# Two-layer modulated trunk of gated causal convolutions with post layer norms

A Trainium2 kernel in Tile, and a series of changes to it. Each change is traced through the code, then its result is given.

The kernel runs a 31-tap gated convolution layer and then a 3-tap gated layer over 2048 tokens, each closed by an output projection, a residual and a layer norm. TensorE computes the input projections as seven-part Strassen-style products of operands split into high and low float32r halves, accumulating mainly in four `mm` banks. VectorE, ScalarE and GpSimd run convolution taps, splits and norms as small steps that `tick` places between products. Tiles come from tagged slots such as `u` (56), `uf` (6) and `acc` (3), while `h_dram`, `z_dram`, `acc_dram`, `cc_dram` and `x1_dram` carry intermediates through DRAM. Tile orders reads and writes of each tile, the helpers `load` and `flush` add queue order, and matmuls and transposes stay in program order.

## The inputs

The reference program's inputs, by name, type and shape:

~~~text
x: float32 [1, 2048, 1024]
c: float32 [1, 1024]
ada_w: float32 [2, 1024, 3072]
ada_b: float32 [2, 3072]
a_w_in: float32 [1, 1024, 3072]
a_b_in: float32 [1, 3072]
a_conv_w: float32 [1, 31, 1024]
a_conv_b: float32 [1, 1024]
a_ln_g: float32 [1, 1024]
a_ln_b: float32 [1, 1024]
a_w_out: float32 [1, 1024, 1024]
a_b_out: float32 [1, 1024]
b_w_in: float32 [1, 1024, 4096]
b_conv_w: float32 [1, 3, 1024]
b_w_out: float32 [1, 1024, 1024]
post_ln_g: float32 [2, 1024]
post_ln_b: float32 [2, 1024]
~~~

## The kernel

This version passes the check below.

~~~python
from collections import deque
from contextlib import ExitStack
import concourse.bass as bass
import concourse.tile as tile
from concourse import mybir
from concourse.masks import make_identity
from concourse._compat import with_exitstack
F32 = mybir.dt.float32
F32R = mybir.dt.float32r
AF = mybir.ActivationFunctionType
ALU = mybir.AluOpType
PSUM = bass.MemoryType.PSUM
DRAM = bass.MemoryType.DRAM
P = 128
D = 1024
S = 2048
K = D // P
KH = K // 2
T = 512
NT = T // P
NQ = S // T
KA = 31
KB = 3
HA = KA // 2
DEPTH = 2
ALPHA = (2.0 * DEPTH) ** 0.25
EPS = 1e-5
BOOST = 100000
BUFS = dict(u=56, raw=4, s=1, w=5, ta=8, hin=1, xk=2, xs=1, pt=1, acc=3, tv=2, uf=6)
BANKS = dict(mm=4, tp=2, conv=2)
RATE = dict(a=3.2, b=3.4, o=1)
LAG = 8
LEAD = 3
@with_exitstack
def hybrid_trunk(ctx, tc, x, c, ada_w, ada_b, a_w_in, a_b_in, a_conv_w, a_conv_b,
                 a_ln_g, a_ln_b, a_w_out, a_b_out, b_w_in, b_conv_w, b_w_out,
                 post_ln_g, post_ln_b, out):
    nc = tc.nc
    pool = lambda name, bufs=1, **kw: ctx.enter_context(tc.tile_pool(name=name, bufs=bufs, **kw))
    const = pool("const")
    dram = pool("dram", space=DRAM)
    sb = pool("sb")
    psum = pool("psum", space=PSUM)
    def st(tag, shape, name, dtype=F32):
        return sb.tile(shape, dtype, tag=tag, bufs=BUFS[tag], name=name)
    def bank(tag, name):
        return psum.tile([P, T], F32, tag=tag, bufs=BANKS[tag], name=name)
    chains = {}
    def load(dst, src, chain="w"):
        with ExitStack() as order:
            for key in {"w", chain}:
                if key in chains:
                    order.enter_context(tc.issue_after(chains[key]))
            chains[chain] = nc.sync.dma_start(dst, src).ins
    def store(dst, src):
        nc.sync.dma_start(dst, src)
    late = []
    def store_late(dst, src, then=None):
        late.append((dst, src, then))
    def flush(after=None):
        with ExitStack() as order:
            if after is not None:
                order.enter_context(tc.issue_after(after.ins))
            for dst, src, _ in late:
                nc.scalar.dma_start(dst, src)
        for *_, then in late:
            if then is not None:
                then()
        late.clear()
    urgent = lambda: tc.high_priority(offset=BOOST)
    def matmul(*args, **kw):
        return tc.keep_in_program_order(nc.tensor.matmul(*args, **kw))
    def transpose(*args):
        return tc.keep_in_program_order(nc.tensor.transpose(*args))
    clock = [0]
    waiting = []
    def defer(ticks, job):
        waiting.append((clock[0] + ticks, job))
    due_taps = [0.0]
    def tick(taps, *gens):
        clock[0] += 1
        due_taps[0] += taps
        conv_steps(int(due_taps[0]))
        due_taps[0] -= int(due_taps[0])
        for gen in gens:
            next(gen, None)
        due = [job for at, job in waiting if at <= clock[0]]
        waiting[:] = [w for w in waiting if w[0] > clock[0]]
        for job in due:
            job()
    ident = const.tile([P, P], F32, name="ident")
    make_identity(nc, ident)
    ones = const.tile([P, P], F32, name="ones")
    nc.vector.memset(ones, 1.0)
    mhalf = const.tile([P, 1], F32, name="mhalf")
    nc.gpsimd.memset(mhalf, -0.5)
    half_col = const.tile([P, 1], F32, name="half_col")
    nc.vector.memset(half_col, 0.5)
    col = {}
    cols = lambda v: v.rearrange("(j p) -> j p", p=P)
    first = [("c", cols(c[0]), K),
             ("ada_b0", cols(ada_b[0]), 3 * K)]
    second = [("ada_b1", cols(ada_b[1]), 3 * K),
              ("b_in", cols(a_b_in[0]), 3 * K),
              ("conv_b", cols(a_conv_b[0]), K),
              ("ln_g", cols(a_ln_g[0]), K),
              ("ln_b", cols(a_ln_b[0]), K),
              ("post_g", cols(post_ln_g[0]), K),
              ("post_b", cols(post_ln_b[0]), K),
              ("wb", b_conv_w[0].rearrange("k (j p) -> (k j) p", p=P), KB * K)]
    wa = a_conv_w[0].rearrange("k (j p) -> (k j) p", p=P)
    half = KA * K // 2
    def place_columns(ct, g):
        o = 0
        for key, ap, m in g:
            col[key] = ct[:, o:o + m]
            o += m
    rows_in = {}
    def load_rows(gi, g):
        rt = st("acc", [P, P], f"rt{gi}")
        o = 0
        for key, ap, m in g:
            load(rt[o:o + m, :], ap)
            o += m
        return rt
    def load_columns(gi, g, ct=None):
        n = sum(r[2] for r in g)
        rt = rows_in.pop(gi) if gi in rows_in else load_rows(gi, g)
        pt = bank("conv", f"ptc{gi}")
        transpose(pt[:, :n], rt[:n, :], ident[:n, :n])
        if ct is None:
            ct = const.tile([P, n], F32, name=f"cols{gi}")
        nc.vector.tensor_copy(ct, pt[:, :n])
        place_columns(ct, g)
    second_columns = const.tile([P, sum(r[2] for r in second)], F32, name="second_columns")
    place_columns(second_columns, second)
    load_columns(0, first)
    cond = const.tile([P, K], F32, name="cond")
    nc.scalar.activation(cond, col["c"], AF.Silu)
    w1 = const.tile([P, KA, K], F32, name="w1")
    w2 = const.tile([P, HA + 1, K], F32, name="w2")
    taps_1 = [("wa0", wa[:half], half)]
    taps_2 = [("wa1", wa[half:], KA * K - half)]
    def tap_tables():
        flat = w1.rearrange("p k e -> p (k e)")
        load_columns(2, taps_1, flat[:, :half])
        load_columns(3, taps_2, flat[:, half:])
        nc.vector.tensor_copy(w2[:, 0], w1[:, 0])
        nc.vector.tensor_tensor(w2[:, 1:], w1[:, 2::2], w1[:, 1::2], op=ALU.add)
    dt_ = lambda shape, name: dram.tile(shape, F32, name=name)
    h_dram = [dt_([P, 2, HA + S // 2], f"h_dram{e}") for e in range(K)]
    z_dram = dt_([NQ, K, P, T], "z_dram")
    acc_dram = dt_([NQ, K, P, T], "acc_dram")
    cc_dram = dt_([NQ, K, P, T], "cc_dram")
    x1_dram = dt_([NQ, NT, P, D], "x1_dram")
    gb_dram = dt_([2, P, T], "gb_dram")
    w_dram = [dt_([2, K, P, 2, T], f"w_dram{l}") for l in range(2)]
    zero = const.tile([P, 2, HA], F32, name="zero")
    nc.gpsimd.memset(zero, 0.0)
    def zero_window(e):
        with tc.issue_after(chains["w"]):
            store(h_dram[e][:, :, :HA], zero)
    quarters = lambda ap: ap.rearrange("(s m two) d -> s two m d", s=2, two=2)
    def rows_of(ap, q, t):
        return quarters(ap)[q // 2, q % 2][t * P:(t + 1) * P]
    def split(src, hi, lo, eng=None):
        nc.scalar.copy(hi, src)
        (eng or nc.gpsimd).tensor_tensor(lo, src, hi.bitcast(F32), op=ALU.subtract)
    def u_tile(src, name, eng=None):
        hi = st("u", [P, T], name + "h", F32R)
        lo = st("u", [P, T], name + "l", F32R)
        split(src, hi, lo, eng)
        return hi, lo
    UN = ("b11", "b21", "t1", "t2", "b22", "t3", "t4")
    def u_columns(xk, hf, k, su, bu, name):
        pt = bank("tp", f"ptx{name}{hf}_{k}")
        for t in range(NT):
            transpose(pt[:, t * P:(t + 1) * P], xk[:, t], ident)
        f = st("uf", [P, T], f"uf{name}{hf}_{k}")
        with urgent():
            nc.scalar.activation(f, pt, AF.Identity, scale=su(k), bias=bu(k))
        return f
    def u_block(src, sc, hf, k, su, bu, name, tag):
        xk = st(tag, [P, NT, P], f"xk{name}{hf}_{k}")
        load(xk, quarters(src)[sc, hf][:, k * P:(k + 1) * P]
             .rearrange("(t p) j -> p t j", p=P), "u")
        return u_columns(xk, hf, k, su, bu, name)
    def u_first(U, fs, name):
        with urgent():
            U["b11"].append(u_tile(fs[0], name + "b11"))
            U["b21"].append(u_tile(fs[1], name + "b21"))
    def u_second(U, f0, f1, name):
        (b11, b21), (b12, b22) = f0, f1
        tt = lambda o, a, b: nc.vector.tensor_tensor(o, a, b, op=ALU.subtract)
        with urgent():
            tt(b11, b12, b11)
            U["t1"].append(u_tile(b11, name + "t1", nc.vector))
            U["b22"].append(u_tile(b22, name + "b22"))
            tt(b11, b22, b11)
            U["t2"].append(u_tile(b11, name + "t2"))
            tt(b12, b22, b12)
            U["t3"].append(u_tile(b12, name + "t3"))
            t4 = st("uf", [P, T], f"{name}t4")
            tt(t4, b21, b11)
            U["t4"].append(u_tile(t4, name + "t4", nc.vector))
    def u_stages(U, f0s, f1s, name):
        tt = lambda o, a, b: nc.vector.tensor_tensor(o, a, b, op=ALU.subtract)
        pairs = [(*f0, *f1) for f0, f1 in zip(f0s, f1s)]
        t4s = []
        def add(key, i, src):
            U[key].append(u_tile(src, f"{name}{i}{key}", nc.vector))
        with urgent():
            for i, (b11, b21, b12, b22) in enumerate(pairs):
                tt(b11, b12, b11)
                add("t1", i, b11)
            for i, (b11, b21, b12, b22) in enumerate(pairs):
                tt(b11, b22, b11)
                add("t2", i, b11)
            for i, (b11, b21, b12, b22) in enumerate(pairs):
                tt(b12, b22, b12)
                t4s.append(st("uf", [P, T], f"{name}t4_{i}"))
                tt(t4s[i], b21, b11)
            for i, (b11, b21, b12, b22) in enumerate(pairs):
                add("b22", i, b22)
            for i, (b11, b21, b12, b22) in enumerate(pairs):
                add("t3", i, b12)
            for i, (b11, b21, b12, b22) in enumerate(pairs):
                add("t4", i, t4s[i])
    kept = {}
    PARTS = (1, 2, 5, 6, 3, 7, 4)
    class Pair:
        def __init__(self, w, key, c0, c1, sc, U, before, after):
            self.w, self.key, self.c0, self.c1, self.sc = w, key, c0, c1, sc
            self.U, self.before, self.after = U, before, after
            self.name = f"{key[0]}{key[1]}_{sc}"
            self.parts, self.t, self.banks = {}, {}, {}
            self.gen = None
            self.adds = (nc.gpsimd, nc.gpsimd)
            self.tags = dict(x="mm", y="mm", z="mm")
        def part(self, p):
            if self.gen is None:
                self.gen = self.make()
            while p not in self.parts:
                next(self.gen)
            return self.parts[p]
        def make(self):
            if self.key in kept:
                for n, p in enumerate(PARTS):
                    wt = st("w", [P, 2, KH, P], f"w{self.name}_{p}", F32R)
                    load(wt.bitcast(F32), kept[self.key][n])
                    self.parts[p] = wt
                    yield
                return
            keep = kept[self.key] = dt_([7, P, 2, KH, P], f"kept{self.name}")
            def blocks(j, c):
                raw = st("raw", [P, K, P], f"raw{self.name}_{j}")
                load(raw, self.w[:, c:c + P].rearrange("(k p) j -> p k j", p=P))
                raw = raw.rearrange("p (i b) j -> p b i j", b=2)
                return raw[:, 0], raw[:, 1]
            a11, a12 = blocks(0, self.c0)
            tt, tt2 = (eng.tensor_tensor for eng in self.adds)
            for n, p in enumerate(PARTS):
                if p == 5:
                    a21, a22 = blocks(1, self.c1)
                    s = st("s", [P, KH, P], f"s{self.name}")
                src = s if p in (5, 6, 3) else None
                if p == 1:
                    src = a11
                elif p == 2:
                    src = a12
                elif p == 5:
                    tt(s, a21, a22, op=ALU.add)
                elif p == 6:
                    tt(s, s, a11, op=ALU.subtract)
                elif p == 3:
                    tt2(s, a12, s, op=ALU.subtract)
                elif p == 7:
                    tt2(a11, a11, a21, op=ALU.subtract)
                    src = a11
                else:
                    src = a22
                wt = st("w", [P, 2, KH, P], f"w{self.name}_{p}", F32R)
                split(src, wt[:, 0], wt[:, 1])
                store_late(keep[n], wt.bitcast(F32))
                self.parts[p] = wt
                yield
        BANK = {1: "x", 6: "x", 7: "x", 4: "x", 2: "y", 5: "z", 3: "z"}
        BLOCK = {1: "b11", 2: "b21", 3: "b22", 4: "t4", 5: "t1", 6: "t2", 7: "t3"}
        def mm(self, p, i):
            b = self.BANK[p]
            if b not in self.banks:
                self.banks[b] = bank(self.tags[b], f"p{b}{self.name}")
            ps, wt = self.banks[b], self.part(p)
            uh, ul = self.U[self.BLOCK[p]][i]
            first = p in (1, 2, 5)
            start, stop = first and i == 0, i == KH - 1
            matmul(ps, wt[:, 0, i], uh, start=start, stop=False,
                             skip_group_check=not first)
            matmul(ps, wt[:, 0, i], ul, start=False, stop=False,
                             skip_group_check=not first)
            matmul(ps, wt[:, 1, i], uh, start=False, stop=stop,
                             skip_group_check=not first)
        def evacuate(self, p):
            t, bk = self.t, self.banks
            scale, bias0, bias1 = self.before
            def snap(key, b, scale, bias):
                t[key] = st("ta", [P, T], f"{key}{self.name}")
                if bias is None:
                    done = nc.scalar.copy(t[key], bk[b])
                else:
                    done = nc.scalar.activation(t[key], bk[b], AF.Identity, scale=scale, bias=bias)
                flush(done)
            def add(key, b, scale):
                if scale == 1.0:
                    nc.vector.tensor_tensor(t[key], bk[b], t[key], op=ALU.add)
                else:
                    nc.vector.scalar_tensor_tensor(out=t[key], in0=bk[b], scalar=scale, in1=t[key],
                                                   op0=ALU.mult, op1=ALU.add)
            with urgent():
                if p == 1:
                    snap("c11", "x", scale, bias0)
                elif p == 6:
                    snap("c12", "x", scale, bias0)
                elif p == 5:
                    snap("c22", "z", 1.0, bias1)
                elif p == 2:
                    add("c11", "y", scale)
                    self.after(self, "c11")
                elif p == 3:
                    add("c12", "z", scale)
                    self.after(self, "c12")
                elif p == 7:
                    add("c22", "x", 1.0)
                    self.after(self, "c22")
                else:
                    self.after(self, "c21")
    def product(pair, p, ks=range(KH)):
        for i in ks:
            pair.mm(p, i)
            if i == KH - 1:
                pair.evacuate(p)
    def order_of(n, first=0):
        seq = []
        for p in range(first, n - 3):
            seq += [(p, 3), (p + 1, 1), (p, 7), (p + 1, 2), (p + 1, 5), (p, 4), (p + 1, 6)]
        c, a, b = n - 3, n - 2, n - 1
        return seq + [(c, 3), (a, 1), (c, 7), (b, 1), (c, 4)] + [
            (a, 2), (b, 2), (a, 5), (a, 6), (a, 3), (b, 5), (b, 6), (b, 3),
            (a, 7), (b, 7), (a, 4), (b, 4)]
    mod0 = const.tile([P, KH, 2, 2], F32, name="mod0")
    su0 = lambda k: mod0[:, k // 2, 1, k % 2:k % 2 + 1]
    bu0 = lambda k: mod0[:, k // 2, 0, k % 2:k % 2 + 1]
    ab0 = const.tile([P, 2, K], F32, name="ab0")
    nc.vector.tensor_copy(ab0[:, 0], col["ada_b0"][:, :K])
    nc.vector.tensor_scalar(ab0[:, 1], col["ada_b0"][:, K:2 * K], 1.0, None, op0=ALU.add)
    def modulation_a(i):
        pm = bank("conv", f"pm{i}")
        raws = []
        last = st("raw", [P, 2, 2, 2 * P], f"adal{i}")
        for j in range(K):
            raw = last[:, j - 6] if j > 5 else st("u", [P, 2, 2 * P], f"adak{i}_{j}")
            load(raw, ada_w[0, j * P:(j + 1) * P, :2 * D].rearrange("p (m d) -> p m d", m=2)
                 [:, :, 2 * i * P:(2 * i + 2) * P])
            raws.append(raw)
        acc = raws[0]
        with urgent():
            nc.vector.tensor_scalar(acc, acc, cond[:, :1], None, op0=ALU.mult)
            for j in range(1, 4):
                nc.vector.scalar_tensor_tensor(out=acc, in0=raws[j], scalar=cond[:, j:j + 1],
                                               in1=acc, op0=ALU.mult, op1=ALU.add)
        for m in range(2):
            for b in range(2):
                o = m * 2 + b
                for j in range(4, K):
                    matmul(pm[:, o:o + 1], raws[j][:, m, b * P:(b + 1) * P],
                           cond[:, j:j + 1], start=(j == 4), stop=False)
                matmul(pm[:, o:o + 1], acc[:, m, b * P:(b + 1) * P], ones[:, :1],
                       start=False, stop=True)
        with urgent():
            for m in range(2):
                nc.vector.tensor_tensor(mod0[:, i, m], pm[:, 2 * m:2 * m + 2],
                                        ab0[:, m, 2 * i:2 * i + 2], op=ALU.add)
    sh1 = const.tile([P, K], F32, name="sh1")
    sc1 = const.tile([P, K], F32, name="sc1")
    post_sc = const.tile([P, K], F32, name="post_sc")
    post_sh = const.tile([P, K], F32, name="post_sh")
    def post_affine():
        nc.vector.tensor_tensor(post_sc, col["post_g"], sc1, op=ALU.mult)
        nc.vector.tensor_tensor(post_sh, col["post_b"], sc1, op=ALU.mult)
        nc.vector.tensor_tensor(post_sh, post_sh, sh1, op=ALU.add)
    def ada_sum(l, m, h, res):
        o = m * D + h * T
        acc = res[l, m, h] = st("uf", [P, T], f"ada{l}_{m}_{h}")
        for kk in range(0, K, 2):
            raw = st("raw", [P, 2, T], f"adaw{l}_{m}_{h}_{kk}")
            load(raw, ada_w[l, kk * P:(kk + 2) * P, o:o + T].rearrange("(j p) n -> p j n", p=P),
                 "back")
            for j in range(2):
                nc.scalar.activation(raw[:, j], raw[:, j], AF.Identity,
                                     scale=cond[:, kk + j:kk + j + 1])
            if kk == 0:
                nc.gpsimd.tensor_tensor(acc, raw[:, 0], raw[:, 1], op=ALU.add)
            else:
                for j in range(2):
                    nc.gpsimd.tensor_tensor(acc, acc, raw[:, j], op=ALU.add)
            yield
    def modulation_b(m, h, acc):
        mod = (sh1, sc1)[m]
        pm = bank("tp", f"pmb{m}_{h}")
        for j in range(4):
            matmul(pm[:, j:j + 1], acc[:, j * P:(j + 1) * P], ones[:, :1], start=True, stop=True)
        o = m * K + h * 4
        nc.vector.scalar_tensor_tensor(out=mod[:, h * 4:(h + 1) * 4], in0=pm[:, :4],
                                       scalar=float(m), in1=col["ada_b1"][:, o:o + 4],
                                       op0=ALU.add, op1=ALU.add)
    def fold_gate(l, h, w_out, acc, bias=None):
        sl = slice(h * T, (h + 1) * T)
        grow = st("uf", [P, T], f"grow{l}_{h}")
        load(grow, ada_b[l:l + 1, 2 * D + h * T:2 * D + (h + 1) * T].broadcast_to([P, T]), "back")
        pg = bank("tp", f"pg{l}_{h}")
        matmul(pg, ones, acc, start=True, stop=True)
        nc.vector.tensor_tensor(grow, pg, grow, op=ALU.add)
        nc.gpsimd.tensor_scalar(grow, grow, 1.0 / ALPHA, None, op0=ALU.mult)
        if bias is not None:
            row = st("uf", [P, T], f"gb{l}_{h}")
            load(row, bias[0:1, sl].broadcast_to([P, T]), "back")
            nc.gpsimd.tensor_tensor(row, row, grow, op=ALU.mult)
            store_late(gb_dram[h], row)
        for k in range(K):
            w = st("raw", [P, 2, T], f"wf{l}_{h}_{k}")
            load(w[:, 1], w_out[k * P:(k + 1) * P, sl], "back")
            nc.gpsimd.tensor_tensor(w[:, 1], w[:, 1], grow, op=ALU.mult)
            wr = w.bitcast(F32R)
            split(w[:, 1], wr[:, 0], wr[:, 1])
            store_late(w_dram[l][h, k], w)
            yield
    todo = deque()
    ready = {}
    stats = {}
    carry = const.tile([P, K], F32, name="carry")
    nc.gpsimd.memset(carry, 0.0)
    negb = const.tile([P, K], F32, name="negb")
    def conv_a(e, sc):
        R = HA + 1
        tiles = {}
        even = lambda r: tiles["h"][:, 0, r:r + T]
        odd = lambda r: tiles["h"][:, 1, r + 1:r + 1 + T]
        both = lambda r: tiles["xs"][:, r:r + T]
        name = f"{sc}_{e}"
        def mac(out, src, w, acc, op=ALU.add):
            nc.vector.scalar_tensor_tensor(out=tiles[out], in0=src, scalar=w, in1=tiles[acc],
                                           op0=ALU.mult, op1=op)
        def begin():
            h = tiles["h"] = st("hin", [P, 2, HA + T], f"h{name}")
            nc.sync.dma_start(h, h_dram[e][:, :, sc * T:sc * T + HA + T])
            a = tiles["a"] = bank("conv", f"pca{name}")
            b = tiles["b"] = bank("conv", f"pcb{name}")
            nc.scalar.activation(b, odd(0), AF.Identity, scale=w1[:, 1, e:e + 1])
            lead = tiles["lead"] = st("tv", [P, T], f"lead{name}")
            nc.scalar.activation(lead, even(0), AF.Identity, scale=w1[:, 0, e:e + 1])
            for r in range(1, LEAD):
                part = st("tv", [P, T], f"part{name}_{r}")
                nc.scalar.activation(part, even(r), AF.Identity, scale=w1[:, 2 * r, e:e + 1])
                nc.gpsimd.tensor_tensor(lead, lead, part, op=ALU.add)
            xs = tiles["xs"] = st("xs", [P, HA + T], f"xs{name}")
            nc.gpsimd.tensor_tensor(xs, h[:, 0], h[:, 1], op=ALU.add)
        def tap_e(r):
            mac("a", even(r), w1[:, 2 * r, e:e + 1], "lead" if r == LEAD else "a")
        def tap_o(r):
            mac("b", odd(r), w1[:, 2 * r + 1, e:e + 1], "b")
        def turn():
            pt = tiles["t"] = st("pt", [P, 1 + T], f"pt{name}")
            nc.gpsimd.tensor_copy(pt[:, :1], carry[:, e:e + 1])
            nc.scalar.copy(pt[:, 1:], tiles["b"])
            nc.gpsimd.tensor_copy(carry[:, e:e + 1], pt[:, T:])
        def out_even():
            y = tiles["y0"] = st("acc", [P, T], f"acc0{name}")
            nc.vector.scalar_tensor_tensor(out=y, in0=tiles["a"],
                                           scalar=col["conv_b"][:, e:e + 1],
                                           in1=tiles["t"][:, :T], op0=ALU.add, op1=ALU.add)
            given(y, 2 * sc)
        def both_less():
            nc.vector.scalar_tensor_tensor(out=tiles["a"], in0=tiles["a"],
                                           scalar=negb[:, e:e + 1], in1=tiles["t"][:, 1:],
                                           op0=ALU.add, op1=ALU.add)
            b = tiles["b"] = bank("conv", f"pcd{name}")
            nc.scalar.activation(b, both(R // 2), AF.Identity, scale=w2[:, R // 2, e:e + 1])
        def tap_s(r):
            if r < R // 2:
                mac("a", both(r), w2[:, r, e:e + 1], "a", ALU.subtract if r == 0 else ALU.add)
            else:
                mac("b", both(r), w2[:, r, e:e + 1], "b")
        def out_odd():
            y = st("acc", [P, T], f"acc1{name}")
            nc.scalar.copy(y, tiles["b"])
            nc.vector.tensor_tensor(y, tiles["a"], y, op=ALU.add)
            given(y, 2 * sc + 1)
        def given(y, q):
            store(acc_dram[q, e], y)
            defer(LAG, lambda: statistics(e, q, y))
        todo.append(begin)
        evens, odds = deque(range(LEAD, R)), deque(range(1, R - 1))
        order = [odds.popleft(), odds.popleft()]
        todo.extend(lambda r=r: tap_o(r) for r in order)
        while evens or odds:
            if evens:
                todo.append(lambda r=evens.popleft(): tap_e(r))
            if odds:
                todo.append(lambda r=odds.popleft(): tap_o(r))
        todo.insert(len(todo) - 1, turn)
        todo.append(out_even)
        todo.append(both_less)
        for r in range(R // 2):
            todo.append(lambda r=r: tap_s(r))
            if r:
                todo.append(lambda r=r: tap_s(R // 2 + r))
        todo.append(out_odd)
    emitted = [0] * NQ
    held = [False]
    def release():
        held[0] = False
    def statistics(e, q, acc):
        if held[0]:
            defer(1, lambda: statistics(e, q, acc))
            return
        emitted[q] += 1
        if q not in stats:
            stats[q] = const.tile([P, NT, K, 6], F32, tag="s6", bufs=3, name=f"s6{q}")
        pt = bank("tp", f"pl{q}_{e}")
        for t in range(NT):
            transpose(pt[:, t * P:(t + 1) * P], acc[:, t * P:(t + 1) * P], ident)
        with urgent():
            for t in range(NT):
                nc.vector.bn_stats(stats[q][:, t, e, :], pt[:, t * P:(t + 1) * P])
    def conv_steps(n):
        for _ in range(min(n, len(todo))):
            todo.popleft()()
    w_in_a, w_in_b = a_w_in[0], b_w_in[0]
    half_b = const.tile([P, 2, K], F32, name="half_b")
    windows = set()
    def after_ag(e, sc):
        def window(pair, key, hf):
            store_late(h_dram[e][:, hf, HA + sc * T:HA + (sc + 1) * T], pair.t[key],
                       lambda: windows.add((e, sc, hf)))
        def after(pair, key):
            t = pair.t
            hb = half_b[:, 1, e:e + 1]
            if key == "c22":
                flush(nc.scalar.activation(t["c22"], t["c22"], AF.Tanh, scale=0.5, bias=hb))
                nc.vector.scalar_tensor_tensor(out=t["c22"], in0=t["c22"], scalar=1.0, in1=t["c12"],
                                               op0=ALU.add, op1=ALU.mult)
                window(pair, "c22", 1)
            elif key == "c21":
                t["c21"] = st("ta", [P, T], f"c21{pair.name}")
                flush(nc.scalar.activation(t["c21"], pair.banks["x"], AF.Tanh, scale=0.5, bias=hb))
                nc.vector.scalar_tensor_tensor(out=t["c21"], in0=t["c21"], scalar=1.0, in1=t["c11"],
                                               op0=ALU.add, op1=ALU.mult)
                window(pair, "c21", 0)
        return after
    def after_zz(e, sc):
        def after(pair, key):
            t = pair.t
            hf = int(key in ("c12", "c22"))
            if key == "c21":
                t["c21"] = st("ta", [P, T], f"c21{pair.name}")
                flush(nc.scalar.activation(t["c21"], pair.banks["x"], AF.Silu,
                                           bias=col["b_in"][:, 2 * K + e + 1:2 * K + e + 2]))
            else:
                flush(nc.scalar.activation(t[key], t[key], AF.Silu))
            store_late(z_dram[sc * 2 + hf, e + int(key in ("c21", "c22"))], t[key])
        return after
    def pairs_a(sc, U):
        bias = lambda m, e: col["b_in"][:, m * K + e:m * K + e + 1]
        res = []
        for e in range(K):
            res.append(Pair(w_in_a, ("a", e), e * P, D + e * P, sc, U,
                            (0.5, half_b[:, 0, e:e + 1], None), after_ag(e, sc)))
            if e % 2:
                f = e - 1
                res.append(Pair(w_in_a, ("z", f), 2 * D + f * P, 2 * D + e * P, sc, U,
                                (1.0, bias(2, f), bias(2, e)), after_zz(f, sc)))
        return res
    def a_norm(q, gs):
        assert emitted[q] == K
        flush()
        held[0] = True
        mv = const.tile([P, 2, NT], F32, tag="mvn", bufs=2, name=f"mv{q}")
        sb_ = const.tile([P, 2, NT], F32, tag="sbn", bufs=2, name=f"sb{q}")
        with urgent():
            for t in range(NT):
                nc.vector.bn_aggr(mv[:, :, t], stats[q][:, t])
            nc.vector.tensor_scalar(sb_[:, 1], mv[:, 1], EPS, None, op0=ALU.add)
            nc.gpsimd.tensor_tensor(sb_[:, 0], sb_[:, 1], mhalf.broadcast_to([P, NT]), op=ALU.pow)
            nc.vector.scalar_tensor_tensor(out=sb_[:, 1], in0=mv[:, 0], scalar=-1.0, in1=sb_[:, 0],
                                           op0=ALU.mult, op1=ALU.mult)
        rows = []
        for i in range(2):
            pt = bank("tp", f"pb{q}_{i}")
            with urgent():
                for t in range(NT):
                    transpose(pt[:, t * P:(t + 1) * P],
                                        sb_[:, i, t:t + 1].broadcast_to([P, P]), ident)
            rows.append(pt)
        yield
        for e in range(K):
            v = st("uf", [P, T], f"v{q}_{e}")
            load(v, acc_dram[q, e], "n")
            zz = st("uf", [P, T], f"zz{q}_{e}")
            load(zz, z_dram[q, e], "n")
            with urgent():
                nc.vector.tensor_tensor(v, rows[0], v, op=ALU.mult)
                nc.vector.tensor_tensor(v, rows[1], v, op=ALU.add)
                nc.scalar.activation(v, v, AF.Silu, scale=col["ln_g"][:, e:e + 1],
                                     bias=col["ln_b"][:, e:e + 1])
                nc.vector.tensor_tensor(v, v, zz, op=ALU.mult)
                gs.append(u_tile(v, f"ga{q}_{e}", nc.vector if e % 2 else nc.gpsimd))
            yield
        defer(5, release)
    def b_gate(q, gs):
        for e in range(K):
            v = st("uf", [P, T], f"vb{q}_{e}")
            load(v, cc_dram[q, e], "n")
            with urgent():
                gs.append(u_tile(v, f"gb{q}_{e}", nc.vector if e % 2 else nc.gpsimd))
    def row_tiles(name, src):
        ts = []
        for h in range(2):
            r = st("u", [P, T], f"{name}_{h}")
            load(r, src(h), "r")
            ts.append(r)
        return ts
    def out_rows(q, l):
        wide = lambda ap: (lambda h: ap[:, h * T:(h + 1) * T].broadcast_to([P, T]))
        rows = [row_tiles(f"g{l}_{q}", wide(post_ln_g[l:l + 1, :])),
                row_tiles(f"b{l}_{q}", wide(post_ln_b[l:l + 1, :]))]
        if l == 0:
            rows.append(row_tiles(f"gb{q}", lambda h: gb_dram[h]))
        return rows
    def mixer_out(q, l, gs, rows, fs=None):
        g, b, *gb = rows
        mid = lambda t: x1_dram[q, t]
        ends = [(lambda t, ap=ap: rows_of(ap, q, t)) for ap in (x, out)]
        src, dst = ((ends[0], mid), (mid, ends[1]))[l]
        rts, s6s, late_ = {}, [], deque()
        def residual(t, h):
            rt = rts[t, h] = st("ta", [P, T], f"r{l}_{q}_{t}_{h}")
            load(rt, src(t)[:, h * T:(h + 1) * T], "r")
            if l == 0:
                with urgent():
                    nc.gpsimd.tensor_tensor(rt, rt, gb[0][h], op=ALU.add)
            if h == 0:
                s6s.append(const.tile([P, 2, 6], F32, tag="s6o", bufs=5, name=f"s6{l}_{q}_{t}"))
        def finish(t, rs, mv):
            nb = const.tile([P, 1], F32, tag="nb", bufs=6, name=f"nb{l}_{q}_{t}")
            nc.vector.scalar_tensor_tensor(out=nb, in0=mv[:, 0:1], scalar=-1.0, in1=rs,
                                           op0=ALU.mult, op1=ALU.mult)
            for h in range(2):
                nc.scalar.activation(rts[t, h], rts[t, h], AF.Identity, scale=rs, bias=nb)
            if l == 0:
                defer(5 if q % 2 else 8, lambda: columns(t))
            else:
                affine(t, (nc.vector, nc.vector))
        def affine(t, engines):
            for h in range(2):
                r, eng = rts[t, h], engines[h]
                eng.tensor_tensor(r, r, g[h], op=ALU.mult)
                eng.tensor_tensor(r, r, b[h], op=ALU.add)
                store(dst(t)[:, h * T:(h + 1) * T], r)
        def columns(t):
            for h in range(2):
                pt = bank("tp", f"ptx{q}_{t}_{h}")
                for j in range(4):
                    transpose(pt[:, j * P:(j + 1) * P], rts[t, h][:, j * P:(j + 1) * P], ident)
                with urgent():
                    for j in range(4):
                        k = h * 4 + j
                        nc.scalar.activation(fs[k][:, t * P:(t + 1) * P],
                                             pt[:, j * P:(j + 1) * P], AF.Identity,
                                             scale=post_sc[:, k:k + 1], bias=post_sh[:, k:k + 1])
            affine(t, (nc.gpsimd, nc.vector))
        def evacuate(t, h):
            r = rts[t, h]
            with urgent():
                nc.vector.tensor_tensor(r, pss[t], r, op=ALU.add)
                nc.vector.bn_stats(s6s[t][:, h, :], r)
                if h == 1:
                    mv = const.tile([P, 2], F32, tag="mv", bufs=6, name=f"mv{l}_{q}_{t}")
                    nc.vector.bn_aggr(mv, s6s[t])
                    rs = const.tile([P, 1], F32, tag="rs", bufs=6, name=f"rs{l}_{q}_{t}")
                    nc.vector.tensor_scalar(rs, mv[:, 1:2], EPS / ALPHA ** 2, None, op0=ALU.add)
                    nc.gpsimd.tensor_tensor(rs, rs, mhalf, op=ALU.pow)
                    finish(t, rs, mv)
        for t in range(NT):
            residual(t, 0)
        yield
        for h in range(2):
            tags = ("conv", "conv", "tp", "tp") if l == 1 and h == 1 else ("mm",) * NT
            pss = [bank(tag, f"po{l}_{q}_{h}_{t}") for t, tag in enumerate(tags)]
            ws = {}
            ks = [[k] for k in range(K)]
            if h == 1 and (l == 0 or q == NQ - 1):
                ks[4:] = [[4, 5, 6, 7]]
            for group in ks:
                for k in group:
                    ws[k] = st("w", [P, 2, T], f"wr{l}_{q}_{h}_{k}", F32R)
                    load(ws[k].bitcast(F32), w_dram[l][h, k])
                for t in range(NT):
                    for k in group:
                        sl = slice(t * P, (t + 1) * P)
                        (gh, gl), wt = gs[k], ws[k]
                        matmul(pss[t], gh[:, sl], wt[:, 0], start=(k == 0), stop=False)
                        matmul(pss[t], gh[:, sl], wt[:, 1], start=False, stop=False)
                        matmul(pss[t], gl[:, sl], wt[:, 0], start=False, stop=(k == K - 1))
                    if group[-1] == K - 1:
                        evacuate(t, h)
                    if len(group) > 1:
                        yield
                if h == 0 and group[0] >= 4:
                    residual(group[0] - 4, 1)
                if len(group) == 1:
                    yield
    halo_b = const.tile([P, 2, K], F32, name="halo_b")
    nc.gpsimd.memset(halo_b, 0.0)
    cc_tiles, gates = {}, {}
    def after_cv(e, sc):
        wbc = lambda k: col["wb"][:, k * K + e:k * K + e + 1]
        def conv(pair, hbs):
            for hf in range(2):
                nc.gpsimd.tensor_copy(hbs[hf][:, :1], halo_b[:, hf, e:e + 1])
                nc.gpsimd.tensor_copy(halo_b[:, hf, e:e + 1], hbs[hf][:, T:T + 1])
            for hf in range(2):
                views = [hbs[hf][:, 1:1 + T], hbs[1 - hf][:, hf:hf + T], hbs[hf][:, :T]]
                cc = cc_tiles[e, sc, hf] = st("ta", [P, T + 1], f"cc{pair.name}_{hf}")[:, :T]
                nc.scalar.activation(cc, views[0], AF.Identity, scale=wbc(2))
                for k in (1, 0):
                    nc.vector.scalar_tensor_tensor(out=cc, in0=views[2 - k], scalar=wbc(k),
                                                   in1=cc, op0=ALU.mult, op1=ALU.add)
            for job in gates.pop((e, sc), ()):
                job()
        def after(pair, key):
            t = pair.t
            if key == "c22":
                hb = t["hb1"] = st("ta", [P, T + 1], f"hb1{pair.name}")
                nc.gpsimd.tensor_tensor(hb[:, 1:], t["c12"], t["c22"], op=ALU.mult)
            elif key == "c21":
                hb = st("ta", [P, T + 1], f"hb0{pair.name}")
                nc.vector.tensor_tensor(hb[:, 1:], pair.banks["x"], t["c11"], op=ALU.mult)
                conv(pair, (hb, t["hb1"]))
        return after
    def after_zb(e, sc):
        def after(pair, key):
            t = pair.t
            seen = t.setdefault("seen", set())
            seen.add(key)
            def once_there(job):
                if (e, sc, 1) in cc_tiles:
                    job()
                else:
                    gates.setdefault((e, sc), []).append(job)
            def gate(hf, src, eng):
                def job():
                    cc = cc_tiles[e, sc, hf]
                    eng.tensor_tensor(cc, src, cc, op=ALU.mult)
                once_there(job)
            def done(hf):
                once_there(lambda: store_late(cc_dram[sc * 2 + hf, e], cc_tiles[e, sc, hf]))
            if key in ("c11", "c12"):
                flush(nc.scalar.activation(t[key], t[key], AF.Silu))
            if key == "c12":
                gate(0, t["c11"], nc.gpsimd)
                gate(1, t["c12"], nc.gpsimd)
            if key == "c22":
                gate(1, t["c22"], nc.gpsimd)
            if key == "c21":
                gate(0, pair.banks["x"], nc.vector)
                done(0)
            if key in ("c12", "c22") and {"c12", "c22"} <= seen:
                done(1)
        return after
    def pairs_b(sc, U):
        res = []
        for e in range(K):
            res.append(Pair(w_in_b, ("c", e), D + e * P, 2 * D + e * P, sc, U,
                            (1.0, None, None), after_cv(e, sc)))
            res.append(Pair(w_in_b, ("b", e), 3 * D + e * P, e * P, sc, U,
                            (1.0, None, None), after_zb(e, sc)))
        return res
    US = {(l, sc): {n: [] for n in UN} for l in range(2) for sc in range(2)}
    col1 = lambda t: (lambda k: t[:, k:k + 1])
    gs = {(l, q): [] for l in range(2) for q in range(NQ)}
    wanted = deque((e, sc) for sc in range(2) for e in range(K))
    def queue_convs():
        while wanted and all(wanted[0] + (hf,) in windows for hf in range(2)):
            conv_a(*wanted.popleft())
    def u_parts(U, f0, f1, name):
        u_first(U, f0, name)
        u_second(U, f0, f1, name)
    pa = [pairs_a(sc, US[0, sc]) for sc in range(2)]
    n_a = len(pa[0])
    early = ((0, 1), (0, 2), (0, 5), (1, 1))
    def first_products(pairs, ks):
        for k in ks:
            for p, r in early:
                product(pairs[p], r, [k])
    for i in range(KH + 1):
        if i < KH:
            if i == 2:
                rows_in[1] = load_rows(1, second)
            if i == 3:
                rows_in[2] = load_rows(2, taps_1)
                rows_in[3] = load_rows(3, taps_2)
            modulation_a(i)
            fs = [[u_block(x, 0, hf, 2 * i + b, su0, bu0, "ua0", "ta") for b in range(2)]
                  for hf in range(2)]
            u_parts(US[0, 0], *fs, f"ua0{i}")
        if i == 0:
            for p in (1, 2, 5):
                pa[0][0].part(p)
        if i == 3:
            load_columns(1, second, second_columns)
            nc.vector.tensor_scalar(half_b[:, 0], col["b_in"][:, :K], 0.5, None, op0=ALU.mult)
            nc.vector.tensor_scalar(half_b[:, 1], col["b_in"][:, K:2 * K], 0.5, None,
                                    op0=ALU.mult)
            nc.vector.tensor_scalar(negb, col["conv_b"], -1.0, None, op0=ALU.mult)
        if i == 4:
            tap_tables()
        if i:
            first_products(pa[0], [i - 1])
    def slowly(gen, ticks=2):
        due = 0
        for _ in gen:
            due += ticks
            while due >= 1:
                yield
                due -= 1
    def background(res):
        w = a_w_out[0]
        yield from slowly(ada_sum(1, 0, 0, res), 1.5)
        yield from slowly(ada_sum(1, 0, 1, res), 1.5)
        yield from slowly(ada_sum(1, 1, 0, res), 1.5)
        modulation_b(0, 0, res[1, 0, 0])
        yield from slowly(ada_sum(1, 1, 1, res), 1.5)
        modulation_b(0, 1, res[1, 0, 1])
        yield from slowly(ada_sum(0, 2, 0, res), 1.5)
        modulation_b(1, 0, res[1, 1, 0])
        yield from slowly(ada_sum(0, 2, 1, res), 1.5)
        modulation_b(1, 1, res[1, 1, 1])
        post_affine()
        yield from slowly(fold_gate(0, 0, w, res[0, 2, 0], a_b_out))
        yield from slowly(fold_gate(0, 1, w, res[0, 2, 1], a_b_out))
    def background_b():
        res = {}
        for h in range(2):
            for _ in ada_sum(1, 2, h, res):
                yield
                yield
        for h in range(2):
            for _ in fold_gate(1, h, b_w_out[0], res[1, 2, h]):
                yield
                yield
                yield
    def second_u():
        for i in range(KH):
            f0, f1 = [], []
            for b in range(2):
                for hf, fs in ((0, f0), (1, f1)):
                    fs.append(u_block(x, 1, hf, 2 * i + b, su0, bu0, "ua1", "xk"))
                    if hf == 0 or b == 0:
                        yield
            u_parts(US[0, 1], f0, f1, f"ua1{i}")
            yield
    back = background({})
    late_a, late_b = n_a - 2, n_a - 1
    moves = {(late_b, 2): 2, (late_a, 5): 2, (late_a, 6): 1, (late_a, 3): 1, (late_b, 5): 1,
             (late_b, 6): 1, (late_b, 3): 2, (late_a, 7): 1, (late_b, 7): 1, (late_a, 4): 2,
             (late_b, 4): 2}
    head = [(0, 6)]
    order_a = [at for at in head + order_of(n_a) if at not in early]
    coming = second_u()
    for n, (p, r) in enumerate(order_a):
        product(pa[0][p], r)
        if n < K:
            zero_window(n)
        for n in range(moves.get((p, r), 0)):
            next(coming)
        if (p, r) in ((late_b, 3), (late_a, 4)):
            k = 0 if r == 3 else 1
            product(pa[1][0], 1, [k])
            product(pa[1][0], 2, [k])
        queue_convs()
        tick(1 if (p, r) in moves else RATE["a"])
    flush()
    product(pa[1][0], 5, [0, 1])
    product(pa[1][1], 1, [0, 1])
    first_products(pa[1], [2, 3])
    norms = {q: a_norm(q, gs[0, q]) for q in range(NQ)}
    fu = {}
    outs = {}
    def begin_out(q, l, rows):
        if l == 0:
            fu[q] = [st("u", [P, T], f"ub{q}_{k}") for k in range(K)]
        outs[l, q] = mixer_out(q, l, gs[l, q], rows, fu.get(q))
        next(outs[l, q])
    def wait(n, gen):
        for _ in range(n):
            yield
        yield from gen
    def run_out(l, q, *beside):
        for _ in outs[l, q]:
            tick(RATE["o"], *beside)
        for gen in beside:
            for _ in gen:
                pass
    def join_first(sc):
        for i in range(KH):
            u_first(US[1, sc], fu[2 * sc][2 * i:2 * i + 2], f"ub{sc}{i}")
            yield
    def join(sc):
        halves = [[fu[2 * sc + h][2 * i:2 * i + 2] for i in range(KH)] for h in range(2)]
        u_stages(US[1, sc], *halves, f"ub{sc}")
    def need(q):
        while emitted[q] < K:
            tick(4)
    def ending(pairs, order, rate, q, *beside):
        a, b = len(pairs) - 2, len(pairs) - 1
        gens = list(beside)
        for p, r in order:
            if (p, r) == (b, 5):
                rows = out_rows(q, 0)
            if (p, r) == (a, 6):
                need(q)
                gens.append(norms[q])
            product(pairs[p], r)
            queue_convs()
            tick(1 if norms[q] in gens else rate, *gens)
        for gen in gens:
            for _ in gen:
                pass
        flush()
        begin_out(q, 0, rows)
        return rows
    rows = ending(pa[1], order_a, RATE["a"], 0, back)
    need(1)
    run_out(0, 0, wait(6, norms[1]))
    begin_out(1, 0, rows)
    run_out(0, 1, wait(9, join_first(0)))
    start = [(0, 1), (0, 2), (1, 1), (1, 2), (2, 1), (2, 2), (0, 5), (0, 6), (0, 3), (0, 7),
             (1, 5), (0, 4), (1, 6)]
    pb = [pairs_b(sc, US[1, sc]) for sc in range(2)]
    n_b = len(pb[0])
    order_b = start + [at for at in order_of(n_b, 1) if at not in start]
    for sc in range(2):
        pb[sc][2].tags["y"] = "tp"
    def with_join(sc, order):
        for n, at in enumerate(order):
            if n == 6:
                join(sc)
            yield at
    for pair in pb[0]:
        pair.adds = (nc.vector, nc.gpsimd)
    rows = ending(pb[0], with_join(0, order_b), RATE["b"], 2)
    need(3)
    run_out(0, 2, wait(6, norms[3]))
    begin_out(3, 0, rows)
    run_out(0, 3, wait(9, join_first(1)))
    back = background_b()
    for n, (p, r) in enumerate(with_join(1, order_b)):
        if (p, r) == (n_b - 1, 5):
            rows = out_rows(0, 1)
        if (p, r) == (n_b - 1, 6):
            for _ in back:
                pass
            b_gate(0, gs[1, 0])
        product(pb[1][p], r)
        tick(0, *([back] if n > 8 else ()))
    flush()
    for q in range(NQ):
        begin_out(q, 1, rows)
        if q:
            b_gate(q, gs[1, q])
        run_out(1, q)
_INS = ["x", "c", "ada_w", "ada_b", "a_w_in", "a_b_in", "a_conv_w", "a_conv_b", "a_ln_g", "a_ln_b",
        "a_w_out", "a_b_out", "b_w_in", "b_conv_w", "b_w_out", "post_ln_g", "post_ln_b"]
def kernel(**inputs):
    import numpy as _np
    import concourse.bacc as _bacc
    import concourse.tile as _tile
    from concourse import mybir as _mybir
    from concourse.bass_utils import run_bass_kernel_spmd as _run
    nc = _bacc.Bacc("TRN2", target_bir_lowering=False, num_devices=1)
    arrays, args = {}, []
    for name in _INS:
        a = _np.ascontiguousarray(inputs[name])
        if name == "x":
            a = a.reshape(S, D)
        arrays[f"in_{name}_dram"] = a
        args.append(nc.dram_tensor(f"in_{name}_dram", a.shape, _mybir.dt.from_np(a.dtype),
                                   kind="ExternalInput").ap())
    args.append(nc.dram_tensor("out_0_dram", (S, D), F32, kind="ExternalOutput").ap())
    with _tile.TileContext(nc, schedule_with_timeline_sim=True) as tc:
        hybrid_trunk(tc, *args)
    r = _run(nc, [arrays], core_ids=[0])
    return r.results[0]["out_0_dram"].reshape(1, S, D)
~~~

## The check

Each version is built for the chip and then run in the instruction-level simulator with its race detector on. The run must end, and the outputs must be finite and agree with the reference within bounds. A version can fail by a data race (a PSUM bank conflict among them), a semaphore race, a deadlock, NaN or inf, wrong values, a read of memory that it has not written, or a refusal by the build. The simulator fills memory that was never written with NaN and refuses most reads of bytes that still belong to an earlier tile. Tile gives a tile its slot at its first write; tiles of one tag take their slots in the order in which the code first writes them, while other ready work may be reordered; a deadlock over slots is found when the kernel is built.

## Change 1, to the kernel above

~~~diff
--- before.py
+++ after.py
@@ -197,7 +197,7 @@
             U["t1"].append(u_tile(b11, name + "t1", nc.vector))
             U["b22"].append(u_tile(b22, name + "b22"))
             tt(b11, b22, b11)
-            U["t2"].append(u_tile(b11, name + "t2"))
+            U["t2"].append(u_tile(b11, name + "t2", nc.gpsimd if name < "ua1" else nc.vector))
             tt(b12, b22, b12)
             U["t3"].append(u_tile(b12, name + "t3"))
             t4 = st("uf", [P, T], f"{name}t4")
@@ -859,12 +859,22 @@
                 yield
                 yield
                 yield
+    ux_dram = dt_([2, K, P, T], "ux_dram")
+    def columns_early():
+        for k in range(K):
+            for hf in range(2):
+                f = u_block(x, 1, hf, k, su0, bu0, "ua1", "xk")
+                store_late(ux_dram[hf, k], f)
+                yield
     def second_u():
         for i in range(KH):
             f0, f1 = [], []
             for b in range(2):
                 for hf, fs in ((0, f0), (1, f1)):
-                    fs.append(u_block(x, 1, hf, 2 * i + b, su0, bu0, "ua1", "xk"))
+                    k = 2 * i + b
+                    f = st("uf", [P, T], f"ux{hf}_{k}")
+                    load(f, ux_dram[hf, k], "u")
+                    fs.append(f)
                     if hf == 0 or b == 0:
                         yield
             u_parts(US[0, 1], f0, f1, f"ua1{i}")
@@ -877,6 +887,7 @@
     head = [(0, 6)]
     order_a = [at for at in head + order_of(n_a) if at not in early]
     coming = second_u()
+    transposed = slowly(columns_early(), 4)
     for n, (p, r) in enumerate(order_a):
         product(pa[0][p], r)
         if n < K:
@@ -888,7 +899,7 @@
             product(pa[1][0], 1, [k])
             product(pa[1][0], 2, [k])
         queue_convs()
-        tick(1 if (p, r) in moves else RATE["a"])
+        tick(0 if (p, r) in moves else RATE["a"], transposed)
     flush()
     product(pa[1][0], 5, [0, 1])
     product(pa[1][1], 1, [0, 1])
~~~

The change transposes the second half of x early through `columns_early`, parks the columns in `ux_dram`, has `second_u` load them back, and adjusts one split engine and the conv rate. Two things are to be checked: whether every `ux_dram` block's store is issued by a `flush` before `second_u` traces its load, and whether the six `uf` slots free in first-write order with the late stores holding them.

`slowly(columns_early(), 4)` traces block 2k+hf in the `tick` ending step 4(2k+hf) of `order_a`; the sixteenth block falls in step 60 of steps 0 to 79. Step 61 is (8, 4), whose `after_zz` calls `flush`, and step 62 is (9, 6), whose `snap` does. The first `next(coming)` follows step 69, (11, 2). Every store into `ux_dram` therefore stands in the program before the first load, and Tile orders the load behind it.

Until step 60 one `uf` tile starts every four steps. Its one reader is the store, which `flush` queues after a ScalarE copy or activation; each seven-step round has such snaps at parts 5 and 6. The seventh tile, 24 steps later, waits only on work already traced.

In `second_u` each `i` takes four tiles plus `t4`, five of six slots. Their last readers are splits and subtractions in `u_parts`, traced before the next `i`. Those splits need 14 `u` slots per `i`, and by steps 70, 74, 77 and 79 finished parts have freed 16, 32, 48 and 56. Moving the `t2` split to VectorE keeps SBUF operands, and taps skipped at rate 0 stay in `todo`.

Verdict: it passes the check.

Result: the version passed the check.

## Change 2, on top of change 1

~~~diff
--- before.py
+++ after.py
@@ -655,17 +655,14 @@
             nc.vector.scalar_tensor_tensor(out=nb, in0=mv[:, 0:1], scalar=-1.0, in1=rs,
                                            op0=ALU.mult, op1=ALU.mult)
             for h in range(2):
-                nc.scalar.activation(rts[t, h], rts[t, h], AF.Identity, scale=rs, bias=nb)
-            if l == 0:
-                defer(5 if q % 2 else 8, lambda: columns(t))
-            else:
-                affine(t, (nc.vector, nc.vector))
-        def affine(t, engines):
-            for h in range(2):
-                r, eng = rts[t, h], engines[h]
+                r = rts[t, h]
+                eng = nc.gpsimd if (t + h) % 2 else nc.vector
+                nc.scalar.activation(r, r, AF.Identity, scale=rs, bias=nb)
                 eng.tensor_tensor(r, r, g[h], op=ALU.mult)
                 eng.tensor_tensor(r, r, b[h], op=ALU.add)
                 store(dst(t)[:, h * T:(h + 1) * T], r)
+            if l == 0:
+                defer(6 if q % 2 else 9, lambda: columns(t))
         def columns(t):
             for h in range(2):
                 pt = bank("tp", f"ptx{q}_{t}_{h}")
@@ -676,8 +673,7 @@
                         k = h * 4 + j
                         nc.scalar.activation(fs[k][:, t * P:(t + 1) * P],
                                              pt[:, j * P:(j + 1) * P], AF.Identity,
-                                             scale=post_sc[:, k:k + 1], bias=post_sh[:, k:k + 1])
-            affine(t, (nc.gpsimd, nc.vector))
+                                             scale=sc1[:, k:k + 1], bias=sh1[:, k:k + 1])
         def evacuate(t, h):
             r = rts[t, h]
             with urgent():
~~~

The change moves the post-norm affine and the store into `finish` for both layers, alternating engines, and has `columns` use `sc1` and `sh1` one tick later. Two things are to be checked: whether `rts` carries `g` and `b` exactly once when `columns` scales it, and whether the later `columns` calls still write `fu` before `join_first` and `join` read it.

At `l == 0`, `finish` normalises `r`, multiplies by `g[h]`, adds `b[h]`, stores it, and then defers `columns`, which no longer calls `affine`. All of this touches the same `rts` tile, so Tile holds the transposes until the add is done, on either engine. `modulation_b` already adds `float(m)`, so `sc1` contains the one, and (r·g + b)·`sc1` + `sh1` equals r·`post_sc` + `post_sh` as `post_affine` defines them. The weights enter exactly once.

A layer-0 `run_out` makes 16 ticks: eight single groups, four more, then four for `[4, 5, 6, 7]`. `evacuate(t, 1)` is traced with 12+t ticks done. For even `q`, `defer(9, ...)` gives tick 21+t, which is tick 5+t of the next `run_out`. There `wait(9, join_first(...))` first reads `fu` in tick 10, after the last `columns` in tick 8.

For odd `q`, `defer(6, ...)` gives 18+t, which is ticks 2 to 5 of the following product loop. `with_join` calls `join(sc)` at `n == 6`, after six ticks, so every block of `fu` is written first. The `rts` tiles also leave `ta` one tick later: for even `q`, `columns(0)` and `columns(1)` are traced before the next `evacuate(t, 0)`, and for odd `q`, `columns(0)` is traced before the fifth product, whose bank waits on the first `snap`.

Verdict: it passes the check.

Result: the version passed the check.

## Change 3, to the kernel above

~~~diff
--- before.py
+++ after.py
@@ -676,8 +676,7 @@
                         k = h * 4 + j
                         nc.scalar.activation(fs[k][:, t * P:(t + 1) * P],
                                              pt[:, j * P:(j + 1) * P], AF.Identity,
-                                             scale=post_sc[:, k:k + 1], bias=post_sh[:, k:k + 1])
-            affine(t, (nc.gpsimd, nc.vector))
+                                             scale=sc1[:, k:k + 1], bias=sh1[:, k:k + 1])
         def evacuate(t, h):
             r = rts[t, h]
             with urgent():
@@ -687,7 +686,7 @@
                     mv = const.tile([P, 2], F32, tag="mv", bufs=6, name=f"mv{l}_{q}_{t}")
                     nc.vector.bn_aggr(mv, s6s[t])
                     rs = const.tile([P, 1], F32, tag="rs", bufs=6, name=f"rs{l}_{q}_{t}")
-                    nc.vector.tensor_scalar(rs, mv[:, 1:2], EPS / ALPHA ** 2, None, op0=ALU.add)
+                    nc.gpsimd.tensor_scalar(rs, mv[:, 1:2], EPS / ALPHA ** 2, None, op0=ALU.add)
                     nc.gpsimd.tensor_tensor(rs, rs, mhalf, op=ALU.pow)
                     finish(t, rs, mv)
         for t in range(NT):
~~~

The change has `columns` scale by `sc1` and `sh1`, removes its call to `affine`, and moves the epsilon add on `rs` to GpSimd. Two things are to be checked: whether `rts` already holds the values with `g` and `b` applied when `columns` transposes it, and whether every `x1_dram` tile is stored before `residual` loads it at `l == 1`.

At `l == 0`, `finish` applies only `scale=rs, bias=nb` to `rts[t, h]` and defers `columns(t)`; its `else` branch calls `affine` for layer 1. `columns` now computes `sc1`·r + `sh1`, while `post_affine` carries the norm's weights in `post_sc` and `post_sh`. So `g` and `b` are missing from `fu`. That is a fault, but its values are finite and would show only when the outputs are compared.

`mid(t)`, a block of `x1_dram`, is the `dst` of layer 0 and the `src` of layer 1. The store `store(dst(t)[:, h * T:(h + 1) * T], r)` stands in `affine`, and the diff removes the one call that reaches it with `l == 0`. `mv`, `rs` and `mhalf` lie in SBUF, so the moved epsilon add does no harm.

`begin_out(0, 1, rows)` then runs `residual(0, 0)`, whose `load` reads 512 columns of `x1_dram[0, 0]`. Those bytes were never written, so every element of that block arrives as NaN, before any output can be compared. On a chip the residual would be whatever DRAM held.

Verdict: it produces NaN or inf.

Result: the version produced NaN or inf.

~~~text
NonfiniteError: x1_dram_100 has 65536 nan elements, 100%
~~~

## Change 4, on top of change 1

~~~diff
--- before.py
+++ after.py
@@ -687,15 +687,14 @@
                     mv = const.tile([P, 2], F32, tag="mv", bufs=6, name=f"mv{l}_{q}_{t}")
                     nc.vector.bn_aggr(mv, s6s[t])
                     rs = const.tile([P, 1], F32, tag="rs", bufs=6, name=f"rs{l}_{q}_{t}")
-                    nc.vector.tensor_scalar(rs, mv[:, 1:2], EPS / ALPHA ** 2, None, op0=ALU.add)
+                    nc.gpsimd.tensor_scalar(rs, mv[:, 1:2], EPS / ALPHA ** 2, None, op0=ALU.add)
                     nc.gpsimd.tensor_tensor(rs, rs, mhalf, op=ALU.pow)
                     finish(t, rs, mv)
         for t in range(NT):
             residual(t, 0)
         yield
         for h in range(2):
-            tags = ("conv", "conv", "tp", "tp") if l == 1 and h == 1 else ("mm",) * NT
-            pss = [bank(tag, f"po{l}_{q}_{h}_{t}") for t, tag in enumerate(tags)]
+            pss = [bank("mm", f"po{l}_{q}_{h}_{t}") for t in range(NT)]
             ws = {}
             ks = [[k] for k in range(K)]
             if h == 1 and (l == 0 or q == NQ - 1):
~~~

The change moves the epsilon add on `rs` to GpSimd and gives every `mixer_out` pass its four accumulators from the `mm` banks. Two things are to be checked: whether `evacuate` can empty the `h == 0` banks without needing anything behind the `h == 1` matmuls that reuse them, and whether `rs` is complete, from operands GpSimd can reach, before `finish` reads it.

At `h == 0` the four accumulators fill the four `mm` banks. The reader of each bank is the add in `evacuate(t, 0)`, `nc.vector.tensor_tensor(r, pss[t], r, op=ALU.add)`. Its other operand `rts[t, 0]` is loaded by `residual(t, 0)`, traced before the first `yield`, into a `ta` slot that, in layer 1, earlier work has freed. The `h == 1` matmul with `start=(k == 0)` waits for that add, and the add needs nothing from it.

In the other direction, the next `q` reuses the banks after `evacuate(t, 1)`. That reads `rts[t, 1]`, which `residual(group[0] - 4, 1)` loaded during the `h == 0` pass. In layer 1, the only layer whose banks the diff changes, every such wait points to work traced earlier, so four banks carry both passes.

`mv`, `rs` and `mhalf` are `const` tiles in SBUF. The Trainium skill, under "PSUM — Partial Sum Buffer", bars GpSimd from PSUM, and neither GpSimd instruction touches it. Tile orders `bn_aggr`, the epsilon add, the `pow` and the readers in `finish` through the same tiles, so `rs` is complete when `nb` and the activation use it.

Verdict: it passes the check.

Result: the version passed the check.

## Change 5, to the kernel above

~~~diff
--- before.py
+++ after.py
@@ -206,9 +206,10 @@
     def u_stages(U, f0s, f1s, name):
         tt = lambda o, a, b: nc.vector.tensor_tensor(o, a, b, op=ALU.subtract)
         pairs = [(*f0, *f1) for f0, f1 in zip(f0s, f1s)]
+        eng = lambda i: nc.vector if i % 2 else nc.gpsimd
         t4s = []
         def add(key, i, src):
-            U[key].append(u_tile(src, f"{name}{i}{key}", nc.vector))
+            U[key].append(u_tile(src, f"{name}{i}{key}", eng(i)))
         with urgent():
             for i, (b11, b21, b12, b22) in enumerate(pairs):
                 tt(b11, b12, b11)
@@ -356,9 +357,8 @@
     def modulation_a(i):
         pm = bank("conv", f"pm{i}")
         raws = []
-        last = st("raw", [P, 2, 2, 2 * P], f"adal{i}")
         for j in range(K):
-            raw = last[:, j - 6] if j > 5 else st("u", [P, 2, 2 * P], f"adak{i}_{j}")
+            raw = st("u", [P, 2, 2 * P], f"adak{i}_{j}")
             load(raw, ada_w[0, j * P:(j + 1) * P, :2 * D].rearrange("p (m d) -> p m d", m=2)
                  [:, :, 2 * i * P:(2 * i + 2) * P])
             raws.append(raw)
~~~

The change alternates the low-part subtraction in `u_stages` between GpSimd and VectorE, and loads all eight `modulation_a` blocks into `u` tiles. Two things are to be checked: whether the 56 `u` slots hold eight `adak` tiles beside the live `US[0, 0]` tiles at every `i`, and whether each in-place rewrite of `b11` and `b12` follows the split that reads the old value.

Each `adak` tile is `[P, 2, 2 * P]`, 512 fp32 per partition, the size of a `[P, T]` slot. `u_parts` leaves 7 names × 2 halves = 14 tiles per `i`, so `modulation_a(i)` meets 14·i live tiles: 42 at `i == 3`, and 50 of 56 with eight `adak` tiles. The 14 split tiles of `i == 3` then find six free slots and need those eight back.

The last readers of the `adak` tiles are the `acc` chain and the matmuls into `pm`, and `mod0[:, i]` is computed from these. `su0(k)` and `bu0(k)` read `mod0` before any column of that `i` can be split, so the slots return without waiting on a split.

In `u_stages`, `tt(b11, b22, b11)` is traced after `add("t1", i, b11)`. For even `i` that split's subtraction reads `b11` on GpSimd, and Tile's access history makes VectorE's rewrite wait for it. The old `b12` is read by `tt(b11, b12, b11)`, also before its rewrite, and `add("t3", i, b12)` takes the new value. All operands are SBUF tiles.

Verdict: it passes the check.

Result: the version passed the check.

## Change 6, to the kernel above

~~~diff
--- before.py
+++ after.py
@@ -877,10 +877,8 @@
     head = [(0, 6)]
     order_a = [at for at in head + order_of(n_a) if at not in early]
     coming = second_u()
-    for n, (p, r) in enumerate(order_a):
+    for p, r in order_a:
         product(pa[0][p], r)
-        if n < K:
-            zero_window(n)
         for n in range(moves.get((p, r), 0)):
             next(coming)
         if (p, r) in ((late_b, 3), (late_a, 4)):
@@ -932,7 +930,7 @@
                 gens.append(norms[q])
             product(pairs[p], r)
             queue_convs()
-            tick(1 if norms[q] in gens else rate, *gens)
+            tick(rate, *gens)
         for gen in gens:
             for _ in gen:
                 pass
~~~

The change drops the `zero_window` calls from the first product loop and makes `ending` tick at the full conv rate while a norm runs. Two things are to be checked: whether the first `HA` columns of each `h_dram` tile are written before `conv_a` loads them, and whether the three `acc` slots suffice for conv outputs whose `statistics` wait on `held`.

`h_dram[e]` has `HA + S // 2` = 1039 columns per parity. `window` stores columns `HA + sc * T` up to `HA + (sc + 1) * T`, so the two values of `sc` cover 15 to 1038. Columns 0 to 14 are written by `zero_window`, whose call the diff deletes.

`begin` in `conv_a` loads `h_dram[e][:, :, sc * T:sc * T + HA + T]`; at `sc == 0` that is columns 0 to 526. `queue_convs` waits on `windows`, which records the two `window` stores and nothing about the first fifteen columns. The first conv, `e == 0`, thus reads fifteen never-written columns of each parity on all 128 partitions, and the simulator holds NaN there. A chip would read stale DRAM in place of zero history.

On `acc`: a conv is 47 steps with `out_even` 30th and `out_odd` 47th, so four outputs span at least 64 steps. In the first `ending`, `LAG` and the held time cover 17 product ticks at 3.2 and five at 1, under 61 steps, so three slots suffice there. The first conv's load comes well before that norm and breaks the run.

Verdict: it produces NaN or inf.

Result: the version produced NaN or inf.

~~~text
NonfiniteError: h_dram0_89 has 3840 nan elements, 2.846299810246679%
~~~
